# A change to a kernel

A Trainium2 kernel in raw Bass. Each change is traced through the code before it is run; then its result is given, and at the end why.

## The inputs

From the reference program:

~~~python
D_MODEL = 1024
BATCH = 1
SEQ = 256
DEPTH = 2
ATT_HEADS = 8
ATT_HEAD_DIM = 64
ATT_WIDTH = ATT_HEADS * ATT_HEAD_DIM
DILATED_PATTERNS = ((128, 1), (512, 4), (2048, 16))
ATT_BLOCK = 128
ROPE_THETA = 500000.0
ROPE_DIM = ATT_HEAD_DIM // 4
MLSTM_HEADS = 4
MLSTM_HEAD_DIM = 128
MLSTM_WIDTH = MLSTM_HEADS * MLSTM_HEAD_DIM
MLSTM_CHUNK = 64
CONV_WIDTH = 4
FORGET_BIAS = 3.0
D_FF = 4 * D_MODEL
NORM_EPS = 1e-6
COL_AQ = 0
COL_AK = COL_AQ + ATT_WIDTH
COL_AV = COL_AK + ATT_WIDTH
COL_MQ = COL_AV + ATT_WIDTH
COL_MK = COL_MQ + MLSTM_WIDTH
COL_MV = COL_MK + MLSTM_WIDTH
COL_MO = COL_MV + MLSTM_WIDTH
COL_MI = COL_MO + MLSTM_WIDTH
COL_MF = COL_MI + MLSTM_HEADS
COL_GA = COL_MF + MLSTM_HEADS
COL_GB = COL_GA + D_MODEL
D_IN = COL_GB + D_MODEL
N_BRANCH = 4
BRANCH_W = 256
GM_GROUPS = 4
GM_CHUNK = 128
GM_GD = BRANCH_W // GM_GROUPS
POOL_WINDOWS = (2, 4, 8, 16)
POOL_GD = BRANCH_W // len(POOL_WINDOWS)
ATT_HEADS_2 = 4
ATT_HD = BRANCH_W // ATT_HEADS_2
IDX_HD = 32
def setup_inputs(seed=0):
    out = dict(first_inputs(seed))
    for name, value in second_inputs(seed + 1).items():
        if name != "x":
            out[name + "_2"] = value
    return out
def setup_inputs(seed=0):
    import zlib
    import numpy as np
    out = dict(_drawn_inputs(seed))
    spreads = {}
    factors = {'gm_v_g_2': 3.214, 'conv_ln_b_2': 4.981, 'conv_b_2': 3.331, 'conv_ln_g_2': 2.841}
    for name, (base, spread) in spreads.items():
        noise = np.random.default_rng([zlib.crc32(name.encode()), seed]).standard_normal(out[name].shape)
        drawn = base * np.exp(spread * noise) if base else spread * noise
        out[name] = __import__('jax').numpy.asarray(drawn.astype(out[name].dtype))
    for name, factor in factors.items():
        out[name] = (out[name] * factor).astype(out[name].dtype)
    return out
~~~

## The kernel

This version passes the check below. Parts that the changes do not touch are left out, as marked.

~~~python
import math
from contextlib import ExitStack
import numpy as np
import concourse.bass as bass
from concourse import mybir
from concourse.alu_op_type import AluOpType as ALU
F32, F32R, I32 = mybir.dt.float32, mybir.dt.float32r, mybir.dt.int32
ACT = mybir.ActivationFunctionType
AX = mybir.AxisListType
P = 128
SEQ, DM, DEPTH = 256, 1024, 2
TT = SEQ // P
# ... lines 13 to 16 left out
NEG = -1e30
AH, AD = 8, 64
MH, MD = 4, 128
RH = 8
CONV = 4
CA = 63
FF_A = 16
BW, BH, BD = 256, 4, 64
# ... lines 25 to 27 left out
CB = 99
FF_B = 11
# ... lines 30 to 36 stand in the diff
CARRIED = {n: n for n in ("sc_done", "pT_done", "pT_ready", "pv_done", "max_ready", "exp_ready", "mix_ready", "mixH_ready",
                          "mix_split", "f_evicted")}
CARRIED.update(xT_done="qkT_done", uv_done="yaT_done", hT_done="hnT_done", rbc_done="nm_done", up0_done="s_done",
               xH_ready="qkF_ready", x_ready="ya_split", nH_ready="yaH_ready", n_ready="yb_split")
class Signal:
    def __init__(self, sem, per, start=0):
        self.sem, self.per, self.start = sem, per, start
    def at(self, layer, n):
        return layer * self.per + (self.start + n)
# ... lines 46 to 49 left out
        self.sem, self.per, self.n = sem, per, 0
    def one(self):
        self.n += 1
        return 1
    def at(self, layer, later=0):
        return layer * self.per + (self.n - later)
# ... lines 56 to 65 left out
def mid(ap, n):
    return ap.unsqueeze(1).broadcast_to([ap.shape[0], n, ap.shape[1]])
def last(ap, n):
    return ap.unsqueeze(len(ap.shape)).broadcast_to([*ap.shape, n])
def rsqrt(dve, ch, layer, y, v, t, done=None):
# ... lines 71 to 85 left out
        ins = dve.scalar_tensor_tensor(y, t, -1.5, y, ALU.add, ALU.mult)
# ... lines 87 to 96 left out
def split_low(k, dve, st, layer, c, trips=0):
    s = c % SLOTS
    dve.wait_ge(k.hi_ready, st.count(layer, c, trips))
    dve.tensor_tensor(k.w_lo[:, s, :], k.raw[:, s, :], k.w_hi[:, s, :].bitcast(F32),
                      ALU.subtract).then_inc(k.lo_ready, 1)
# ... lines 102 to 107 left out
    def upto(self, c):
        while self.next <= c:
            self.split(*self.args, self.next)
            self.next += 1
# ... lines 112 to 115 left out
def f_chunk(k, pe, c, banks, rows, act, pairs_ready=None, tiles=2):
    s = c % SLOTS
    hi = k.w_hi[:, s, :].rearrange("p (k n) -> p k n", k=8)
    lo = k.w_lo[:, s, :].rearrange("p (k n) -> p k n", k=8)
# ... lines 120 to 128 left out
def f_pair(k, pe, c, bank, ready=None):
    s = c % SLOTS
    hi = k.w_hi[:, s, :].rearrange("p (k n) -> p k n", k=8)
    lo = k.w_lo[:, s, :].rearrange("p (k n) -> p k n", k=8)
    for n in range(2):
        both = k.ps[:, bank + n, :].rearrange("p (a n) -> p a n", a=2)
        high = k.ps[:, bank + n, 0:SEQ]
# ... lines 136 to 148 left out
def t_last(k, pe, chunks, out, part_done=None):
    for tt in range(TT):
        for n, (c, act) in enumerate(chunks):
            s = c % SLOTS
            hi = k.w_hi[:, s, :].rearrange("p (k n) -> p k n", k=2)
            lo = k.w_lo[:, s, :].rearrange("p (k n) -> p k n", k=2)
# ... lines 155 to 165 left out
def t_chunk(k, pe, c, kts, cols, act, out, first, end, tile_done=None, between=None, part_done=None, enter=None):
# ... lines 167 to 169 left out
    lo = k.w_lo[:, s, :].rearrange("p (k n) -> p k n", k=len(kts))
# ... lines 171 to 197 left out
    ins = act.activation(k.w_hi[:, s, cols], k.raw[:, s, cols], ACT.Copy)
# ... lines 199 to 209 left out
    ins = dve.tensor_tensor(k.w_lo[:, s, cols], k.raw[:, s, cols], k.w_hi[:, s, cols].bitcast(F32), ALU.subtract)
# ... lines 211 to 266 left out
def low_of(k, dve, layer, stage, gain, high, dst, blocks=range(4)):
    for b in blocks:
        dve.wait_ge(k.aH_ready.sem, k.aH_ready.at(layer, 4 * stage + b + 1))
        for kk in range(2):
            kt = 2 * b + kk
            ins = dve.scalar_tensor_tensor(dst[:, kt, :], k.ps[:, 4 + b, kk * SEQ:(kk + 1) * SEQ],
                                           gain[:, kt:kt + 1], high[:, kt, :].bitcast(F32),
                                           ALU.mult, ALU.subtract)
# ... lines 275 to 277 left out
def first_block(nc, k, d, sems, block):
    with ExitStack() as ctx:
        def sb(name, shape, dt=F32):
            return ctx.enter_context(nc.sbuf_tensor(name, shape, dt))
        def sig(name, per, start=0):
            k.signals[name] = Signal(sems.enter_context(nc.semaphore("a_" + name)), per, start)
            return k.signals[name]
# ... lines 285 to 292 stand in the diff
        par = sb("a_par", [P, int(PA_END)])
# ... lines 294 to 296 left out
        angle = sb("angle", [P, 4, TT, RH])
        cos, sin = sb("cos", [P, TT, RH]), sb("sin", [P, TT, RH])
        R1 = sb("R1", [P, 8 * 3 * P])
        R2 = sb("R2", [P, 8 * 3 * P])
        R3 = sb("R3", [P, 8 * (SEQ + CONV - 1)])
        qk_tok = R1[:, 0:TT * 2 * AH * AD].rearrange("p (t h d) -> p t h d", t=TT, h=2 * AH)
        logit = [R1[:, 0:AH * P].rearrange("p (h n) -> p h n", h=AH),
                 R1[:, AH * P:3 * AH * P].rearrange("p (h n) -> p h n", h=AH)]
        qkF = R2[:, 0:8 * SEQ].rearrange("p (f n) -> p f n", f=8)
        pT = R2[:, :].rearrange("p (h b n) -> p h b n", h=AH, b=3)
        z_pad = R3[:, :].rearrange("p (f n) -> p f n", f=8)
        ml_w = [R3[:, 0:MH * SEQ].rearrange("p (h n) -> p h n", h=MH),
                R3[:, MH * SEQ:MH * (SEQ + P)].rearrange("p (h n) -> p h n", h=MH)]
        v_tok = sb("v_tok", [P, TT, AH, AD + 1])
        mv_tok = sb("mv_tok", [P, TT, MH, MD + 1])
        mqk = sb("mqk", [P, 8, SEQ])
        gates = sb("a_gates", [P, 16, SEQ])
        mo = sb("mo", [P, MH, SEQ])
        hn = sb("hn", [P, TT * MH * MD])
        ya = sb("ya", [P, TT * AH * AD])
        hn_v = hn[:, :].rearrange("p (t h d) -> p (t h) d", t=TT, h=MH)
        hn_t = hn[:, :].rearrange("p (t h d) -> p t h d", t=TT, h=MH)
# ... lines 319 to 322 left out
        g_rows = hn[0:MH, :].rearrange("p (a n) -> p a n", a=4)
        forget, fall = hn[32:32 + MH, 0:SEQ], hn[32:32 + MH, SEQ:2 * SEQ]
        ones = sb("ones", [P, SEQ])
        ml_cols = sb("ml_cols", [P, 2, TT, MH])
        exp_m = sb("exp_m", [P, TT, MH])
        small = sb("small", [P, 6, TT * MH])
        rmax = sb("rmax", [P, TT, AH])
        rsum = sb("rsum", [P, TT, AH])
# ... lines 331 to 355 left out
        t_evicted, f_evicted = sig("t_evicted", 4), sig("f_evicted", 14)
        qkT_done, qkF_ready = sig("qkT_done", 4), sig("qkF_ready", 4)
# ... lines 358 to 364 stand in the diff
        hn_ready, hnT_done, yb_ready, ybH_ready, yb_split = (
# ... lines 366 to 380 left out
        def _(pool):
# ... lines 382 to 385 left out
            pool.dma_start(consts[:, KA_ADD:KA_END], d.consts_a[:, KA_ADD:KA_END]).then_inc(const_loaded.sem, 16)
# ... lines 387 to 403 left out
            pool.dma_start(consts[:, KB_ADD:KB_END], d.consts_b[:, KB_ADD:KB_END]).then_inc(k.consts_b_loaded, 16)
        @block.sync
        def _(sp):
            sp.dma_start(pos_i[:, :], d.positions).then_inc(head_loaded.sem, 16)
            sp.dma_start(consts[:, 0:KA_ADD], d.consts_a[:, 0:KA_ADD]).then_inc(head_loaded.sem, 16)
# ... lines 409 to 422 left out
        def _(act):
# ... lines 424 to 428 left out
            for l in range(DEPTH):
                high = Splitter(split_high, k, act, st, l, 2 if l else 1)
# ... lines 431 to 438 left out
                if l == 0:
                    high.upto(1)
# ... lines 441 to 443 left out
                high.upto(2)
# ... lines 445 to 452 left out
                high.upto(8)
# ... lines 454 to 457 left out
                def conv_in(i):
                    high.upto(10 + i)
                    act.wait_ge(k.chunk_done, st.results(l, 8 + i))
                    for n in range(2):
                        f = 2 * i + n
                        ins = act.activation(z_pad[:, f, CONV - 1:], k.ps[:, i % 2, n * SEQ:(n + 1) * SEQ],
                                             ACT.Identity, bias=par[:, PA_BQK + f:PA_BQK + f + 1])
                    ins.then_inc(f_evicted.sem, 1)
                def conv_tanh(j):
                    act.wait_ge(conv_ready.sem, conv_ready.at(l, j + 1))
                    act.activation((hn, ya)[j][:, :], mqk[:, 4 * j:4 * j + 4, :].rearrange("p f n -> p (f n)"),
                                   ACT.Tanh, scale=0.5).then_inc(convt_ready.sem, 1)
# ... lines 470 to 472 left out
                conv_tanh(0)
                conv_in(3)
                high.upto(14)
                act.wait_ge(gate_ready.sem, gate_ready.at(l, 1))
# ... lines 477 to 490 stand in the diff
                        f = 2 * i + n
                        out = mo[:, f, :] if i < 2 else gates[:, f - 4, :]
# ... lines 493 to 504 stand in the diff
                        act.activation(ml_w[s][:, h, :], ml_w[s][:, h, :], ACT.Exp, bias=ml_cols[:, 0, s, h:h + 1])
                act.activation(exp_m[:, :, :], ml_cols[:, 1], ACT.Exp, scale=-1.0).then_inc(et_ready.sem, 1)
# ... lines 507 to 517 stand in the diff
                    for n, b in enumerate(((4, 5), (6, 7), (4, 5))[i]):
                        src = k.ps[:, b, :]
# ... lines 520 to 528 left out
                gate_in(5)
                weights_T(1)
                gate_in(6)
                weights_T(2)
# ... lines 533 to 543 stand in the diff
                    act.wait_ge(mix_ready.sem, mix_ready.at(l, i + 1))
                    act.activation(nH[:, 2 * i:2 * i + 2, :].rearrange("p f n -> p (f n)"), mixed[:, i % 2, :],
                                   ACT.Copy, scale=0.5).then_inc(mixH_ready.sem, 1)
                high.upto(FFC)
                square_sum(k, act, l, 1, 0, junk)
                high.upto(FFC + 1)
                high_of(k, act, l, 2, par[:, PA_MLP:PA_BQK], k.aH)
                square_sum(k, act, l, 1, 1, junk)
                high.upto(FFC + 2)
# ... lines 553 to 568 left out
        def _(dve):
            ch = Chain(k.pre_chain, 0)
            dve.memset(ones[:, :], 1.0).then_inc(k.pre_chain, 1)
            ch.n = 1
            dve.memset(v_tok[:, :, :, AD:AD + 1], 1.0).then_inc(ch.sem, ch.one())
# ... lines 574 to 577 left out
            dve.tensor_tensor(angle[:, 0], last(pos_f[:, :], RH), mid(freq, TT), ALU.mult).then_inc(ch.sem, ch.one())
# ... lines 579 to 585 left out
            c2 = float(np.float32(np.round((two_pi - c1) * 2 ** 21) / 2 ** 21))
            c3 = float(np.float32(two_pi - c1 - c2))
# ... lines 588 to 591 left out
            pi = float(np.nextafter(np.float32(math.pi), np.float32(0)))
# ... lines 593 to 600 left out
            dve.tensor_tensor(k.w_lo[:, 0, 0:CH // 2], k.raw[:, 0, 0:CH // 2], k.w_hi[:, 0, 0:CH // 2].bitcast(F32),
                              ALU.subtract).then_inc(half0_low.sem, 1)
            dve.wait_ge(k.x_loaded, 16 * TT)
            dve.sem_inc(k.x_new.sem, 2 * TT)
            for l in range(DEPTH):
# ... lines 606 to 611 left out
                if l == 0:
                    dve.wait_ge(k.hi_ready, st.count(0, 0))
                    dve.tensor_tensor(k.w_lo[:, 0, CH // 2:CH], k.raw[:, 0, CH // 2:CH], k.w_hi[:, 0, CH // 2:CH].bitcast(F32),
                                      ALU.subtract).then_inc(k.lo_ready, 1)
# ... lines 616 to 622 left out
                dve.memset(z_pad[:, :, 0:CONV - 1], 0.0).then_inc(ch.sem, ch.one())
# ... lines 624 to 628 left out
                for n in range(4):
                    dve.wait_ge(k.chunk_done, st.results(l, 2 * n + 1))
                    for tt in range(TT):
# ... lines 632 to 639 left out
                        elif n == 2:
                            dst, src = v_tok[:, tt, :, 0:AD], src.rearrange("p (h d) -> p h d", h=8)
# ... lines 642 to 647 left out
                    if n == 1:
                        dve.wait_ge(trig_ready.sem, trig_ready.at(0, 2))
                        dve.wait_ge(t_evicted.sem, t_evicted.at(l, 2))
                        tmp = hn[:, :].rearrange("p (a t h r) -> p a t h r", a=4, t=TT, h=2 * AH)
                        for tt in range(TT):
                            q1, q2 = qk_tok[:, tt, :, 0:RH], qk_tok[:, tt, :, RH:2 * RH]
                            cs, sn = mid(cos[:, tt, :], 2 * AH), mid(sin[:, tt, :], 2 * AH)
# ... lines 655 to 657 left out
                            dve.tensor_tensor(q1, tmp[:, 0, tt], tmp[:, 1, tt], ALU.subtract).then_inc(ch.sem, ch.one())
                            ins = dve.tensor_tensor(q2, tmp[:, 2, tt], tmp[:, 3, tt], ALU.add)
                            if tt == 0:
# ... lines 661 to 670 stand in the diff
                            if t == 0:
                                ins = dve.tensor_scalar(mqk[:, f, :], z, w, par[:, PA_CB + f:PA_CB + f + 1],
                                                        ALU.mult, ALU.add)
                            else:
                                ins = dve.scalar_tensor_tensor(mqk[:, f, :], z, w, mqk[:, f, :], ALU.mult, ALU.add)
                            if t < CONV - 1 or f < 4 * j + 3:
# ... lines 677 to 683 stand in the diff
                    dve.scalar_tensor_tensor(v, (hn, ya)[j][:, :], 1.0, v, ALU.add, ALU.mult).then_inc(mqk_ready.sem, 1)
                conv(0)
                low.upto(12)
                conv_silu(0)
                low.upto(13)
                b_row, a_row, negM, m_row = (g_rows[:, i, :] for i in range(4))
                dve.wait_ge(mqk_ready.sem, mqk_ready.at(l, 1))
                dve.wait_ge(k.chunk_done, st.results(l, 12))
                dve.tensor_scalar(a_row, k.ps[0:MH, 2, 0:SEQ], par[0:MH, PA_MG:PA_END], None, ALU.add).then_inc(ch.sem, ch.one())
                dve.tensor_scalar(forget, k.ps[32:32 + MH, 2, 0:SEQ], par[32:32 + MH, PA_MG:PA_END], None, ALU.add)\
                   .then_inc(ch.sem, ch.one())
# ... lines 695 to 701 stand in the diff
                    lo, banks = (0, slice(2, 4)) if qt == 0 else (P, slice(4, 8))
                    src = k.ps[:, banks, :].rearrange("p b (h n) -> p (b h) n", n=n)
                    dve.tensor_tensor(logit[qt], src, mid(att_add[:, lo:lo + n], AH), ALU.add).then_inc(logit_ready.sem, 1)
                def row_max(qt):
                    dve.wait_ge(logit_ready.sem, logit_ready.at(l, 2 - qt))
# ... lines 707 to 745 stand in the diff
                dve.scalar_tensor_tensor(ml_w[0], k.ps[:, 2:4, :].rearrange("p b (h n) -> p (b h) n", n=SEQ),
# ... lines 747 to 752 stand in the diff
                den_t = den.rearrange("p (t h) -> p t h", t=TT)
# ... lines 754 to 756 left out
                sq = R3[:, 0:TT * MH * MD].rearrange("p (g d) -> p g d", d=MD)
# ... lines 758 to 777 left out
                dve.wait_ge(f_evicted.sem, f_evicted.at(l, 6))
# ... lines 779 to 782 left out
                for h in range(MH):
# ... lines 784 to 788 left out
                for qt in range(TT):
                    for par_ in range(2):
                        src = k.ps[:, 4 + 2 * qt + par_, 0:4 * (AD + 1)].rearrange("p (j d) -> p j d", j=4)
                        dve.reciprocal(rsum[:, qt, 4 * par_:4 * par_ + 4], src[:, :, AD]).then_inc(ch.sem, ch.one())
                dve.wait_ge(ch.sem, ch.at(l))
                for qt in range(TT):
                    for par_ in range(2):
                        src = k.ps[:, 4 + 2 * qt + par_, 0:4 * (AD + 1)].rearrange("p (j d) -> p j d", j=4)
                        ins = dve.tensor_tensor(ya_v[:, qt, :, par_, :], src[:, :, 0:AD],
                                                last(rsum[:, qt, 4 * par_:4 * par_ + 4], AD), ALU.mult)
# ... lines 799 to 801 left out
                dve.tensor_tensor(yL[:, 4:8, :].rearrange("p f n -> p (f n)"), hn[:, :],
                                  yH[:, 4:8, :].rearrange("p f n -> p (f n)").bitcast(F32), ALU.subtract).then_inc(yb_split.sem, 1)
                low.upto(23)
                dve.wait_ge(yaH_ready.sem, yaH_ready.at(l, 1))
                dve.tensor_tensor(yL[:, 0:4, :].rearrange("p f n -> p (f n)"),
                                  k.ps[:, 4:6, :].rearrange("p b n -> p (b n)"),
                                  yH[:, 0:4, :].rearrange("p f n -> p (f n)").bitcast(F32), ALU.subtract).then_inc(ya_split.sem, 1)
                low.upto(24)
                dve.wait_ge(f_evicted.sem, f_evicted.at(l, 14))
# ... lines 811 to 817 stand in the diff
                                                   1.0, k.ps[:, b + 1, :], ALU.add, ALU.mult).then_inc(ch.sem, ch.one())
# ... lines 819 to 821 left out
                    dve.scalar_tensor_tensor(nL[:, 2 * i:2 * i + 2, :].rearrange("p f n -> p (f n)"), mixed[:, i % 2, :], 0.5,
                                             nH[:, 2 * i:2 * i + 2, :].rearrange("p f n -> p (f n)").bitcast(F32),
                                             ALU.mult, ALU.subtract).then_inc(mix_split.sem, 1)
# ... lines 825 to 833 left out
                def unit(j, lows, trips=0, q=0):
# ... lines 835 to 842 left out
                    dve.tensor_tensor(hidL[:, j % 3, :], r, hidH[:, j % 3, :].bitcast(F32), ALU.subtract)\
# ... lines 844 to 862 left out
        def _(pe):
# ... lines 864 to 866 left out
            for l in range(DEPTH):
# ... lines 868 to 899 left out
                def feature(i, c):
                    pe.wait_ge(k.lo_ready, st.count(l, c))
                    if i >= 2:
                        pe.wait_ge(f_evicted.sem, f_evicted.at(l, i - 1))
# ... lines 904 to 914 left out
                for qt in (1, 0):
                    n = (qt + 1) * P
                    for h in range(AH):
# ... lines 918 to 922 left out
                        rows_ = slice(e * AD, (e + 1) * AD)
                        ins = pe.matmul(out, qkF[rows_, j, qt * P:(qt + 1) * P], qkF[rows_, 4 + j, 0:n],
                                        start=True, stop=True)
                    ins.then_inc(sc_done.sem, 1)
                feature(5, 14)
                pe.wait_ge(rows_ready.sem, rows_ready.at(l, 1))
                pe.wait_ge(logit_ready.sem, logit_ready.at(l, 1))
                for h in range(MH):
                    pe.matmul(k.ps[:, 4 + h // 2, (h % 2) * SEQ:(h % 2 + 1) * SEQ], sel[:, h, :], g_rows[:, 2, :],
                              start=True, stop=True)
                for i, row in enumerate((1, 3)):
                    for tt in range(TT):
                        ins = pe.transpose(k.ps[:, 6, (2 * i + tt) * MH:(2 * i + tt + 1) * MH], g_rows[:, row, tt * P:(tt + 1) * P], k.ident[0:MH, 0:MH])
# ... lines 936 to 942 stand in the diff
                for h in range(MH):
# ... lines 944 to 948 left out
                for h in range(MH):
# ... lines 950 to 955 left out
                def weights_T(i):
                    for n, b in enumerate(((4, 5), (6, 7), (4, 5))[i]):
                        for s in range(4):
                            if i < 2:
                                h, kb = 4 * i + 2 * n + s // 2, s % 2
                                src = logit[1][:, h, kb * P:(kb + 1) * P]
                            else:
# ... lines 963 to 969 stand in the diff
                weights_T(1)
                for h in range(MH):
                    for tt in range(TT):
# ... lines 973 to 979 stand in the diff
                pe.wait_ge(pT_ready.sem, pT_ready.at(l, 3))
                for qt in range(TT):
                    for h in range(AH):
                        j, e = head_slot(h)
                        out = k.ps[:, 4 + 2 * qt + e, j * (AD + 1):(j + 1) * (AD + 1)]
# ... lines 985 to 994 left out
                for i in range(4):
                    c = 23 + i
                    pe.wait_ge(k.lo_ready, st.count(l, c))
# ... lines 998 to 1007 stand in the diff
                    c = 27 + i
# ... lines 1009 to 1036 left out
(PB_N1, PB_NM, PB_N2, PB_DW, PB_CB, PB_LG, PB_LB, PB_PS, PB_GB, PB_WI, PB_WS, PB_PW, PB_FW, PB_END) = np.cumsum(
# ... lines 1038 to 1042 left out
TAKEN = float(np.float32(-3.3e38))
DVE_B = 109
POOL_B = 63
def second_block(nc, k, d, sems, block):
    with ExitStack() as ctx:
        def sb(name, shape, dt=F32):
            return ctx.enter_context(nc.sbuf_tensor(name, shape, dt))
        def sig(name, per, start=0):
            if name in CARRIED:
                s = k.signals[CARRIED[name]]
                return Signal(s.sem, per, s.at(DEPTH, 0) + start)
            return Signal(sems.enter_context(nc.semaphore("b_" + name)), per, start)
        st = Stream(DEPTH * CA, CB)
        consts = k.consts
        k.ident = consts[:, KB_ID:KB_ADD]
        reach = consts[:, KB_ADD:KB_CNT]
        inv_count = consts[:, KB_CNT:KB_TRI].rearrange("p (f n) -> p f n", f=2)
        tri = consts[:, KB_TRI:KB_ONE]
        ones = consts[:, KB_ONE:KB_END]
# ... lines 1062 to 1081 left out
        logit = rel
# ... lines 1083 to 1144 left out
        f_evicted, hc_ready, conv_done, pool_ready, taps_ready, conv_rest = (
# ... lines 1146 to 1151 left out
        sc_done, l_ready, max_ready, exp_ready = sig("sc_done", 2), sig("l_ready", 2), sig("max_ready", 2), sig("exp_ready", 2)
# ... lines 1153 to 1178 left out
        def norm_gain(n):
            lo = (PB_N1, PB_NM, PB_N2)[n]
# ... lines 1181 to 1184 left out
        def _(pool):
# ... lines 1186 to 1188 left out
            for h in range(BH):
                j, e = head_slot(h)
                for qt in range(TT):
                    n = (qt + 1) * P
                    lo = 0 if qt == 0 else P
                    skew = bass.AP(tensor=d.bias_line.tensor, offset=h * 2 * SEQ + SEQ - 1 - qt * P,
                                   ap=[[BH * 2 * SEQ - 1, P], [1, n]])
                    pool.dma_start(bias[:, 2 * e + j, lo:lo + n], skew).then_inc(bias_moved.sem, 16)
# ... lines 1197 to 1215 left out
            for l in range(DEPTH):
# ... lines 1217 to 1227 left out
                taps = par[:, PB_DW:PB_CB]
                pool.tensor_scalar(taps, taps, 0.5, None, ALU.mult).then_inc(taps_ready.sem, 1)
# ... lines 1230 to 1261 left out
                pool.wait_ge(f_evicted.sem, f_evicted.at(l, 3))
                N = POOL_PAD + SEQ
                add = lambda o, a, s, lo: pool.tensor_tensor(o[:, :, lo:N], a[:, :, lo:N], a[:, :, lo - s:N - s], ALU.add).then_inc(ch.sem, ch.one())
# ... lines 1265 to 1280 left out
                pool.tensor_tensor(pooled[:, :, :], pooled[:, :, :], pz[:, :, POOL_PAD:], ALU.subtract).then_inc(pool_ready.sem, 1)
# ... lines 1282 to 1314 left out
        def _(act):
# ... lines 1316 to 1379 left out
            for l in range(DEPTH):
                high = Splitter(split_high, k, act, st, l, AHEAD_HIGH)
# ... lines 1382 to 1426 left out
                ins.then_inc(f_evicted.sem, 1)
# ... lines 1428 to 1431 left out
                act.activation(flat(conv_y[:, :, :]), k.ps[:, 0, :], ACT.Tanh, scale=0.5).then_inc(f_evicted.sem, 1)
                high.upto(M0 + 7)
                act.wait_ge(k.chunk_done, st.results(l, M0 + 5))
                act.activation(pz[:, :, POOL_PAD:], k.ps[:, 3, :].rearrange("p (f n) -> p f n", f=2), ACT.Copy)\
                   .then_inc(f_evicted.sem, 1)
                high.upto(M0 + 8)
                act.wait_ge(k.chunk_done, st.results(l, M0 + 6))
                act.activation(flat(idxF[:, :, :]), k.ps[:, 0, :], ACT.Copy).then_inc(f_evicted.sem, 1)
# ... lines 1440 to 1442 left out
                for i in range(2):
                    act.wait_ge(k.chunk_done, st.results(l, M0 + 7 + i))
                    act.activation(flat(qkF[:, 2 * i:2 * i + 2, :]), k.ps[:, 1 - i, :], ACT.Copy).then_inc(f_evicted.sem, 1)
# ... lines 1446 to 1451 left out
                def gate_in(i):
                    act.wait_ge(k.chunk_done, st.results(l, G0 + i))
                    act.activation(flat(gates[:, 2 * i:2 * i + 2, :]), k.ps[:, (i + 1) % 2, :], ACT.Tanh, scale=0.5)\
                       .then_inc(f_evicted.sem, 1)
                    high.upto(G0 + i + 3)
                def soft(qt):
                    act.wait_ge(max_ready.sem, max_ready.at(l, 2 - qt))
                    n, lo = (P, 0) if qt == 0 else (2 * P, P)
                    for h in range(BH):
                        ins = act.activation(logit[:, h, lo:lo + n], logit[:, h, lo:lo + n], ACT.Exp,
                                             bias=rmax[:, qt, h:h + 1])
                    ins.then_inc(exp_ready.sem, 1)
# ... lines 1464 to 1524 left out
        def _(dve):
# ... lines 1526 to 1590 left out
            def mlp(l, low, f):
# ... lines 1592 to 1608 left out
                def scale(j, trips=0, q=0):
# ... lines 1610 to 1613 left out
                    dve.tensor_tensor(r, r, mid(r_rows, 2), ALU.mult).then_inc(scaled_ready.sem, 1)
# ... lines 1615 to 1644 left out
            for l in range(DEPTH):
# ... lines 1646 to 1661 left out
                dve.tensor_tensor(wi_lo, wi, wi_hi.bitcast(F32), ALU.subtract).then_inc(wi_split.sem, 1)
# ... lines 1663 to 1680 left out
                dve.tensor_tensor(ws, ws, mid(tri, 4), ALU.mult).then_inc(ch.sem, ch.one())
                dve.wait_ge(vss_ready.sem, vss_ready.at(l, 2))
                dve.tensor_scalar(vstat[:, 1, :], vstat[:, 0, :], 0.5 / BW, 0.5 * EPS, ALU.mult, ALU.add).then_inc(ch.sem, ch.one())
# ... lines 1684 to 1698 left out
                dve.wait_ge(f_evicted.sem, f_evicted.at(l, 2))
# ... lines 1700 to 1745 left out
                def logits(qt):
                    dve.wait_ge(sc_done.sem, sc_done.at(l, 2 - qt))
# ... lines 1748 to 1776 left out
                dve.tensor_scalar(keep[:, :], score[:, :], TAKEN, -NEG, ALU.is_equal, ALU.mult).then_inc(ch.sem, ch.one())
                dve.wait_ge(ch.sem, ch.at(l))
                dve.scalar_tensor_tensor(keep[:, :], keep[:, :], NEG, reach, ALU.add, ALU.add).then_inc(ch.sem, ch.one())
                dve.wait_ge(ch.sem, ch.at(l))
                dve.wait_ge(l_ready.sem, l_ready.at(l, 2))
                for qt, cols in ((1, slice(P, 3 * P)), (0, slice(0, P))):
                    v = logit[:, :, cols]
                    dve.tensor_tensor(v, v, mid(keep[:, cols], BH), ALU.add).then_inc(ch.sem, ch.one())
# ... lines 1785 to 1787 left out
                    dve.tensor_scalar(rmax[:, qt, :], rmax[:, qt, :], -1.0, None, ALU.mult).then_inc(max_ready.sem, 1)
# ... lines 1789 to 1811 left out
                dve.tensor_scalar(cstat[:, 0, :], cstat[:, 0, :], -1.0 / BW, None, ALU.mult).then_inc(ch.sem, ch.one())
# ... lines 1813 to 1820 left out
                dve.tensor_scalar(cstat[:, 1, :], cstat[:, 1, :], 0.5 / BW, 0.5 * EPS, ALU.mult, ALU.add).then_inc(ch.sem, ch.one())
# ... lines 1822 to 1834 left out
                dve.scalar_tensor_tensor(flat(yL[:, 6:8, :]), flat(conv_y[:, :, :]), 0.5, flat(yH[:, 6:8, :]).bitcast(F32),
                                         ALU.mult, ALU.subtract).then_inc(y3_split.sem, 1)
# ... lines 1837 to 1845 left out
                dve.wait_ge(f_evicted.sem, f_evicted.at(l, 22))
# ... lines 1847 to 1881 left out
        def _(pe):
# ... lines 1883 to 1893 left out
            def mlp(l, f):
                n = 2 * f
                base0 = (l * 2 + f) * FF_B
                def up_first(c, bank, tt, kts):
                    s = c % SLOTS
                    hi = k.w_hi[:, s, :].rearrange("p (k n) -> p k n", k=8)
                    lo = k.w_lo[:, s, :].rearrange("p (k n) -> p k n", k=8)
# ... lines 1901 to 1958 left out
            for l in range(DEPTH):
                mlp(l, 0)
                def uv_part(half, tt, kts):
                    s = (M0 + half) % SLOTS
                    hi = k.w_hi[:, s, :].rearrange("p (k n) -> p k n", k=4)
                    lo = k.w_lo[:, s, :].rearrange("p (k n) -> p k n", k=4)
# ... lines 1965 to 1999 left out
                def feature(i):
# ... lines 2001 to 2003 left out
                    elif i == 4:
                        pe.wait_ge(f_evicted.sem, f_evicted.at(l, 1))
                    elif i == 6 or i > 7:
                        pe.wait_ge(f_evicted.sem, f_evicted.at(l, i - 4))
# ... lines 2008 to 2034 left out
                pe.wait_ge(f_evicted.sem, f_evicted.at(l, 3))
                to_features(3, y0).then_inc(y0T_done.sem, 1)
                feature(7)
                pe.wait_ge(f_evicted.sem, f_evicted.at(l, 4))
# ... lines 2039 to 2046 left out
                def scores(qt):
# ... lines 2048 to 2053 left out
                    ins.then_inc(sc_done.sem, 1)
                pe.wait_ge(f_evicted.sem, f_evicted.at(l, 6))
# ... lines 2056 to 2062 left out
                pe.wait_ge(exp_ready.sem, exp_ready.at(l, 2))
# ... lines 2064 to 2084 left out
                for tt in range(TT):
                    for f in range(2):
                        ins = pe.transpose(k.ps[:, 6, tt * BW + f * P:tt * BW + (f + 1) * P], conv_y[:, f, tt * P:(tt + 1) * P], k.ident)
# ... lines 2088 to 2104 left out
                for i in range(4):
# ... lines 2106 to 2111 left out
                    if i == 1:
                        pe.wait_ge(f_evicted.sem, f_evicted.at(l, 22))
# ... lines 2114 to 2125 left out
def tensors(nc, k, ctx):
    def sb(name, shape, dt=F32):
        return ctx.enter_context(nc.sbuf_tensor(name, shape, dt))
# ... lines 2129 to 2131 left out
    k.w_hi, k.w_lo = sb("w_hi", [P, SLOTS, CH], F32R), sb("w_lo", [P, SLOTS, CH], F32R)
    k.x = sb("x", [P, TT, DM])
# ... lines 2134 to 2140 stand in the diff
    k.x_loaded = ctx.enter_context(nc.semaphore("x_loaded"))
    k.pre_chain = ctx.enter_context(nc.semaphore("pre_chain"))
# ... lines 2143 to 2147 left out
def constants_a():
    c = np.zeros((P, KA_END), np.float32)
    t, s = np.arange(SEQ)[:, None], np.arange(SEQ)[None, :]
# ... lines 2151 to 2160 stand in the diff
        c[h, KA_SEL + h * P:KA_SEL + (h + 1) * P] = 1.0
    c[:, KA_FREQ:KA_ADD] = (np.float64(500000.0) ** (-np.arange(0, 2 * RH, 2) / (2 * RH))).astype(np.float32)
# ... lines 2163 to 2170 left out
def pack_first(a, l):
    w, b = a["w_in"][l], a["b_in"][l]
    chunks = []
    for lo in (0, 512, 1024, 2560):
        chunks += t_pack(w[:, lo:lo + 512], 512)
    chunks += f_pack(w[:, 1536:2560])
    gate = np.zeros((P, CH), np.float32)
    gate_b = np.zeros((P, 1), np.float32)
    for lo in (0, 1):
        cols = slice(3584 + lo * MH, 3584 + (lo + 1) * MH)
        gate.reshape(P, 8, 256)[:, :, 32 * lo:32 * lo + MH] = w[:, cols].reshape(8, P, MH).transpose(1, 0, 2)
        gate_b[32 * lo:32 * lo + MH, 0] = b[cols]
# ... lines 2183 to 2195 left out
def constants_b():
    c = np.zeros((P, KB_END), np.float32)
    c[:, KB_ID:KB_ADD] = np.eye(P)
    dist = np.arange(SEQ)[:, None] - np.arange(SEQ)[None, :]
    reach = np.where(dist >= 0, 0.0, OUT_OF_REACH).astype(np.float32)
# ... lines 2201 to 2205 left out
    c[:, KB_TRI:KB_ONE] = np.triu(np.ones((P, P)))
    c[:, KB_ONE:KB_END] = 1.0
    return c
def hot_distances():
    n = np.arange(SEQ)
    large = 16 + (np.log(np.maximum(n, 1) / 16) / math.log(8) * 16).astype(np.int64)
# ... lines 2212 to 2284 left out
~~~

## The check

Each version is built for the chip and then run in the instruction-level simulator with its race detector on. The run must end, and the outputs must be finite and agree with the reference within bounds. A version can fail by a data race, a semaphore race, a deadlock, NaN or inf, wrong values, a read of memory that it has not written, or a refusal by the build. The simulator fills memory that was never written with NaN and refuses most reads of bytes that still belong to an earlier tile.

## Change 1, to the kernel above

~~~diff
--- before.py
+++ after.py
@@ -30,7 +30,7 @@
 NBR = 4
 PA_NORM, PA_MLP, PA_BQK, PA_BMO, PA_BG, PA_CW, PA_CB, PA_MN, PA_MG, PA_END = np.cumsum([0, 8, 8, 8, 4, 16, 32, 8, 4, 1])
 ROWS_A = 4 * 512 + 8
-KA_ID, KA_FREQ, KA_ADD, KA_MULT, KA_CAUS, KA_SEL, KA_END = np.cumsum([0, P, RH, 3 * P, 3 * P, 3 * P, MH * P])
+KA_ID, KA_FREQ, KA_ADD, KA_CAUS, KA_SEL, KA_END = np.cumsum([0, P, RH, 3 * P, 3 * P, MH * P])
 KB_ID, KB_ADD, KB_CNT, KB_TRI, KB_ONE, KB_END = np.cumsum([0, P, 3 * P, 2 * SEQ, P, P])
 AHEAD_HIGH, AHEAD_LOW = 2, 1
 DVE_A = 112
@@ -285,8 +285,7 @@
         st = Stream(0, CA)
         consts = k.consts
         k.ident = consts[:, KA_ID:KA_FREQ]
-        att_add = consts[:, KA_ADD:KA_MULT]
-        att_mult = consts[:, KA_MULT:KA_CAUS]
+        att_add = consts[:, KA_ADD:KA_CAUS]
         ml_add = consts[:, KA_CAUS:KA_SEL]
         sel = consts[0:MH, KA_SEL:KA_END].rearrange("p (h n) -> p h n", h=MH)
         freq = consts[:, KA_FREQ:KA_ADD]
@@ -358,7 +357,7 @@
         conv_ready, convt_ready, mqk_ready = sig("conv_ready", 2), sig("convt_ready", 2), sig("mqk_ready", 2)
         gate_ready, gexp_ready = sig("gate_ready", 1), sig("gexp_ready", 2)
         logit_ready = sig("logit_ready", 2)
-        sc_done, max_ready, exp_ready, p_ready = sig("sc_done", 2), sig("max_ready", 2), sig("exp_ready", 2), sig("p_ready", 2)
+        sc_done, max_ready, exp_ready = sig("sc_done", 2), sig("max_ready", 2), sig("exp_ready", 2)
         rows_ready, nm_done, epre_ready, et_ready = (
             sig("rows_ready", 1), sig("nm_done", 1), sig("epre_ready", 1), sig("et_ready", 1))
         s_done, wt_ready, num_done, num_copied = sig("s_done", 1), sig("wt_ready", 1), sig("num_done", 1), sig("num_copied", 1)
@@ -477,14 +476,13 @@
                 act.activation(fall, fall, ACT.Exp, scale=-1.0).then_inc(gexp_ready.sem, 1)
                 act.wait_ge(gexp_ready.sem, gexp_ready.at(l, 1))
                 act.activation(fall, fall, ACT.Ln, bias=1.0).then_inc(gexp_ready.sem, 1)
-                conv_tanh(1)
                 def soft(qt):
                     act.wait_ge(max_ready.sem, max_ready.at(l, 2 - qt))
                     for h in range(AH):
                         ins = act.activation(logit[qt][:, h, :], logit[qt][:, h, :], ACT.Exp,
                                              bias=rmax[:, qt, h:h + 1], scale=AD ** -0.5)
                     ins.then_inc(exp_ready.sem, 1)
-                def gate_in(i):
+                def gate_in(i, ahead=True):
                     c = 13 + i
                     act.wait_ge(k.chunk_done, st.results(l, c))
                     for n in range(2):
@@ -493,12 +491,12 @@
                         ins = act.activation(out, k.ps[:, i % 2, n * SEQ:(n + 1) * SEQ], ACT.Tanh,
                                              bias=par[:, PA_BMO + f:PA_BMO + f + 1], scale=0.5)
                     ins.then_inc(f_evicted.sem, 1)
-                    high.upto(c + 3)
+                    if ahead:
+                        high.upto(c + 3)
                 high.upto(15)
                 gate_in(0)
-                soft(1)
                 gate_in(1)
-                soft(0)
+                conv_tanh(1)
                 act.wait_ge(epre_ready.sem, epre_ready.at(l, 1))
                 for s in range(TT):
                     for h in range(MH):
@@ -507,11 +505,13 @@
                 if l == 1:
                     act.wait_ge(k.bias_moved, 16)
                 gate_in(2)
+                soft(1)
                 gate_in(3)
                 act.wait_ge(num_done.sem, num_done.at(l, 1))
                 for tt in range(TT):
                     act.activation(hn_t[:, tt, 0:3, :], three(tt)[:, :, 0:MD], ACT.Copy)
                 act.activation(hn_t[:, :, 3, :], fourth[:, :, 0:MD], ACT.Copy).then_inc(num_copied.sem, 1)
+                soft(0)
                 gate_in(4)
                 def weights_T(i):
                     act.wait_ge(pT_done.sem, pT_done.at(l, i + 1))
@@ -533,11 +533,12 @@
                 gate_in(7)
                 act.wait_ge(yb_ready.sem, yb_ready.at(l, 1))
                 act.activation(yH[:, 4:8, :].rearrange("p f n -> p (f n)"), hn[:, :], ACT.Copy).then_inc(ybH_ready.sem, 1)
-                gate_in(8)
+                gate_in(8, False)
                 act.wait_ge(yaT_done.sem, yaT_done.at(l, 1))
                 for b in range(2):
                     ins = act.activation(yH[:, 2 * b:2 * b + 2, :].rearrange("p f n -> p (f n)"), k.ps[:, 4 + b, :], ACT.Copy)
                 ins.then_inc(yaH_ready.sem, 1)
+                high.upto(24)
                 gate_in(9)
                 for i in range(4):
                     high.upto(26 + i)
@@ -661,10 +662,11 @@
                                 ins.then_inc(ch.sem, ch.one())
                         ins.then_inc(rope_ready.sem, 1)
                     low.upto(2 * n + 5)
-                def conv(j):
-                    dve.wait_ge(f_evicted.sem, f_evicted.at(l, 2 * j + 2))
+                def conv(j, taps=range(CONV)):
+                    if 0 in taps:
+                        dve.wait_ge(f_evicted.sem, f_evicted.at(l, 2 * j + 2))
                     dve.wait_ge(ch.sem, ch.at(l))
-                    for t in range(CONV):
+                    for t in taps:
                         for f in range(4 * j, 4 * j + 4):
                             w = par[:, PA_CW + 8 * t + f:PA_CW + 8 * t + f + 1]
                             z = z_pad[:, f, t:t + SEQ]
@@ -677,7 +679,8 @@
                                 ins.then_inc(ch.sem, ch.one())
                         if t < CONV - 1:
                             dve.wait_ge(ch.sem, ch.at(l))
-                    ins.then_inc(conv_ready.sem, 1)
+                    if CONV - 1 in taps:
+                        ins.then_inc(conv_ready.sem, 1)
                 def conv_silu(j):
                     dve.wait_ge(convt_ready.sem, convt_ready.at(l, j + 1))
                     v = mqk[:, 4 * j:4 * j + 4, :].rearrange("p f n -> p (f n)")
@@ -695,7 +698,20 @@
                 dve.wait_ge(ch.sem, ch.at(l))
                 dve.scalar_tensor_tensor(fall, forget, -1.0, forget, ALU.mult, ALU.max).then_inc(gate_ready.sem, 1)
                 low.upto(14)
-                conv(1)
+                one4 = ones[0:MH, :]
+                dve.wait_ge(gexp_ready.sem, gexp_ready.at(l, 2))
+                dve.scalar_tensor_tensor(b_row, forget, 0.0, fall, ALU.min, ALU.subtract).then_inc(ch.sem, ch.one())
+                dve.wait_ge(ch.sem, ch.at(l))
+                dve.tensor_tensor_scan(b_row, one4, b_row, 0.0, ALU.mult, ALU.add).then_inc(ch.sem, ch.one())
+                dve.wait_ge(ch.sem, ch.at(l))
+                dve.tensor_tensor(a_row, a_row, b_row, ALU.subtract).then_inc(ch.sem, ch.one())
+                dve.wait_ge(ch.sem, ch.at(l))
+                dve.tensor_tensor_scan(m_row, a_row, a_row, 0.0, ALU.max, ALU.max).then_inc(ch.sem, ch.one())
+                dve.wait_ge(ch.sem, ch.at(l))
+                dve.tensor_scalar(negM, m_row, -1.0, None, ALU.mult).then_inc(ch.sem, ch.one())
+                dve.wait_ge(ch.sem, ch.at(l))
+                dve.tensor_tensor(m_row, m_row, b_row, ALU.add).then_inc(rows_ready.sem, 1)
+                conv(1, range(1))
                 def masked(qt):
                     dve.wait_ge(sc_done.sem, sc_done.at(l, 2 - qt))
                     n = (qt + 1) * P
@@ -707,39 +723,20 @@
                     dve.tensor_reduce(rmax[:, qt, :], logit[qt], AX.X, ALU.max).then_inc(ch.sem, ch.one())
                     dve.wait_ge(ch.sem, ch.at(l))
                     dve.tensor_scalar(rmax[:, qt, :], rmax[:, qt, :], -(AD ** -0.5), None, ALU.mult).then_inc(max_ready.sem, 1)
-                def patterns(qt):
-                    dve.wait_ge(exp_ready.sem, exp_ready.at(l, 2 - qt))
-                    lo, n = (0, P) if qt == 0 else (P, 2 * P)
-                    dve.tensor_tensor(logit[qt], logit[qt], mid(att_mult[:, lo:lo + n], AH), ALU.mult).then_inc(p_ready.sem, 1)
                 dve.wait_ge(const_loaded.sem, const_loaded.at(0, 16))
                 masked(1)
-                one4 = ones[0:MH, :]
-                dve.wait_ge(gexp_ready.sem, gexp_ready.at(l, 2))
-                dve.scalar_tensor_tensor(b_row, forget, 0.0, fall, ALU.min, ALU.subtract).then_inc(ch.sem, ch.one())
-                dve.wait_ge(ch.sem, ch.at(l))
-                dve.tensor_tensor_scan(b_row, one4, b_row, 0.0, ALU.mult, ALU.add).then_inc(ch.sem, ch.one())
-                dve.wait_ge(ch.sem, ch.at(l))
-                dve.tensor_tensor(a_row, a_row, b_row, ALU.subtract).then_inc(ch.sem, ch.one())
-                dve.wait_ge(ch.sem, ch.at(l))
-                dve.tensor_tensor_scan(m_row, a_row, a_row, 0.0, ALU.max, ALU.max).then_inc(ch.sem, ch.one())
-                dve.wait_ge(ch.sem, ch.at(l))
-                dve.tensor_scalar(negM, m_row, -1.0, None, ALU.mult).then_inc(ch.sem, ch.one())
-                dve.wait_ge(ch.sem, ch.at(l))
-                dve.tensor_tensor(m_row, m_row, b_row, ALU.add).then_inc(rows_ready.sem, 1)
+                masked(0)
                 low.upto(15)
-                row_max(1)
-                masked(0)
-                row_max(0)
-                conv_silu(1)
-                low.upto(16)
-                patterns(1)
+                conv(1, range(1, CONV))
+                dve.wait_ge(conv_ready.sem, conv_ready.at(l, 2))
                 dve.wait_ge(nm_done.sem, nm_done.at(l, 1))
                 src = k.ps[:, 4:6, :].rearrange("p b (h n) -> p (b h) n", n=SEQ)
                 dve.tensor_copy(ml_cols[:, :, :, :].rearrange("p a t h -> p (a t h)"), k.ps[:, 6, 0:2 * TT * MH]).then_inc(ch.sem, ch.one())
                 dve.tensor_tensor(ml_w[0], src, mid(ml_add[:, 0:SEQ], MH), ALU.add).then_inc(ch.sem, ch.one())
                 dve.tensor_tensor(ml_w[1], src[:, :, P:SEQ], mid(ml_add[:, SEQ:SEQ + P], MH), ALU.add).then_inc(epre_ready.sem, 1)
-                patterns(0)
-                low.upto(17)
+                conv_silu(1)
+                low.upto(16)
+                row_max(1)
                 dve.wait_ge(s_done.sem, s_done.at(l, 1))
                 dve.wait_ge(et_ready.sem, et_ready.at(l, 1))
                 scale = MD ** -0.5 / 4
@@ -747,6 +744,8 @@
                                                scale, ml_w[0], ALU.mult, ALU.mult).then_inc(ch.sem, ch.one())
                 dve.scalar_tensor_tensor(ml_w[1], k.ps[:, 7, :].rearrange("p (h n) -> p h n", n=P),
                                          scale, ml_w[1], ALU.mult, ALU.mult).then_inc(wt_ready.sem, 1)
+                low.upto(17)
+                row_max(0)
                 low.upto(18)
                 dve.wait_ge(num_copied.sem, num_copied.at(l, 1))
                 den, r, q_, v_, s_, y_ = (small[:, i, :] for i in range(6))
@@ -811,7 +810,7 @@
                 for i in range(4):
                     low.upto(min(24 + i + 1, FFC))
                     dve.wait_ge(k.chunk_done, st.results(l, 23 + i))
-                    b = 2 * (i % 2)
+                    b = 2 * ((i + 1) % 2)
                     dve.scalar_tensor_tensor(mix_t, gates[:, 2 * i:2 * i + 2, :].rearrange("p f n -> p (f n)"),
                                                    1.0, k.ps[:, b, :], ALU.add, ALU.mult).then_inc(ch.sem, ch.one())
                     dve.scalar_tensor_tensor(mixed[:, i % 2, :], gates[:, 8 + 2 * i:10 + 2 * i, :].rearrange("p f n -> p (f n)"),
@@ -936,7 +935,7 @@
                 ins.then_inc(nm_done.sem, 1)
                 feature(6, 15)
                 pe.wait_ge(mqk_ready.sem, mqk_ready.at(l, 2))
-                pe.wait_ge(max_ready.sem, max_ready.at(l, 2))
+                pe.wait_ge(logit_ready.sem, logit_ready.at(l, 2))
                 for h in range(MH):
                     pe.matmul(k.ps[:, 2 + h // 2, (h % 2) * SEQ:(h % 2 + 1) * SEQ], mqk[:, 4 + h, 0:P], mqk[:, h, :],
                               start=True, stop=True)
@@ -963,7 +962,7 @@
                                 src = logit[0][:, 4 * n + s, :]
                             ins = pe.transpose(k.ps[:, b, s * P:(s + 1) * P], src, k.ident)
                     ins.then_inc(pT_done.sem, 1)
-                pe.wait_ge(p_ready.sem, p_ready.at(l, 1))
+                pe.wait_ge(exp_ready.sem, exp_ready.at(l, 1))
                 weights_T(0)
                 feature(9, 18)
                 pe.wait_ge(hn_ready.sem, hn_ready.at(l, 1))
@@ -973,7 +972,7 @@
                         ins = pe.transpose(k.ps[:, 2 + h // 2, (h % 2) * SEQ + tt * P:(h % 2) * SEQ + (tt + 1) * P], hn_v[:, tt * MH + h, :], k.ident)
                 ins.then_inc(hnT_done.sem, 1)
                 feature(10, 19)
-                pe.wait_ge(p_ready.sem, p_ready.at(l, 2))
+                pe.wait_ge(exp_ready.sem, exp_ready.at(l, 2))
                 pe.wait_ge(pT_ready.sem, pT_ready.at(l, 1))
                 weights_T(2)
                 feature(11, 20)
@@ -998,10 +997,11 @@
                     if i == 0:
                         pe.wait_ge(yb_split.sem, yb_split.at(l, 1))
                         pe.wait_ge(ya_split.sem, ya_split.at(l, 1))
+                    if i == 1:
                         pe.wait_ge(f_evicted.sem, f_evicted.at(l, 14))
                     if i >= 2:
                         pe.wait_ge(mix_ready.sem, mix_ready.at(l, i - 1))
-                    b = 2 * (i % 2)
+                    b = 2 * ((i + 1) % 2)
                     f_chunk(k, pe, c, [b, b + 1], [range(4), range(4, 8)], aop)
                 t_out = lambda tt, h: k.ps[:, 4 + 2 * tt + h, :]
                 for i in range(4):
@@ -2134,7 +2134,7 @@
     k.a = sb("a", [P, 2, KT, SEQ], F32R)
     k.aH, k.aL = k.a[:, 0], k.a[:, 1]
     k.mixH, k.mixL = sb("mixH", [P, 8 * SEQ], F32R), sb("mixL", [P, 8 * SEQ], F32R)
-    k.consts = sb("consts", [P, int(max(KA_END, KB_END))])
+    k.consts = sb("consts", [P, int(max(KA_END, KB_END + BW + TT * P))])
     k.rows = sb("rows", [P, ROWS_A])
     k.par_b = k.rows[:, ROWS_A - int(PB_END):ROWS_A]
     k.ss, k.var, k.rstd, k.tmp = (sb(n, [P, 8]) for n in ("ss", "var", "rstd", "tmp"))
@@ -2151,10 +2151,9 @@
     dist = t - s
     mult = sum(((dist >= 0) & (dist % r == 0) & (dist // r <= w // r)).astype(np.float32)
                for w, r in ((128, 1), (512, 4), (2048, 16)))
-    add = np.where(mult > 0, 0.0, NEG).astype(np.float32)
+    add = np.where(mult > 0, np.log(np.maximum(mult, 1).astype(np.float64)) * AD ** 0.5, NEG).astype(np.float32)
     c[:, KA_ID:KA_FREQ] = np.eye(P)
-    for lo, m in ((KA_ADD, add), (KA_MULT, mult)):
-        c[:, lo:lo + P], c[:, lo + P:lo + 3 * P] = m[:P, :P], m[P:]
+    c[:, KA_ADD:KA_ADD + P], c[:, KA_ADD + P:KA_CAUS] = add[:P, :P], add[P:]
     causal = np.where(dist >= 0, 0.0, NEG).astype(np.float32).T
     c[:, KA_CAUS:KA_CAUS + SEQ], c[:, KA_CAUS + SEQ:KA_SEL] = causal[:P], causal[P:, P:]
     for h in range(MH):
~~~

### Trace

1. The hunks in order.
 - The `KA_` offsets lose `KA_MULT`; `att_mult` goes and `p_ready` goes.
 - ACT: `conv_tanh(1)` moves after `gate_in(1)`. `soft(1)` moves after `gate_in(2)`, and `soft(0)` after the `num_copied` copies. `gate_in(8, False)` defers `high.upto(24)` until after `yaH_ready`.
 - DVE: `conv` takes a tap range; the gate-row chain precedes `conv(1, range(1))`. `masked(0)` follows `masked(1)` directly, `patterns` is removed, and `row_max` and `low.upto(16/17)` move.
 - Mix: banks swap to `2 * ((i + 1) % 2)` on DVE and PE, and the `f_evicted` 14 wait on PE moves to `i == 1`.
 - PE: `max_ready` 2 becomes `logit_ready` 2; `p_ready` becomes `exp_ready`.
 - Host: the `consts` size and the contents of `add` change.

2. Constants. `KA_END` is 128+8+384+384+512 = 1416, and `KB_END` is 128+384+512+128+128 = 1280. The buffer becomes max(1416, 1280+256+256) = 1792, formerly 1800, so SBUF does not grow. `c[:, KA_ADD + P:KA_CAUS]` is columns 264 to 520, 256 wide, and `add[P:]` is 128 by 256. The shapes fit.

3. Does the overlay of the second constants now hit live data? `sel` moves from 1288.. to 904..1416, so the load up to column 1280 now covers most of it. The waits of that DMA are left out. The old `att_mult` at 520..904 also lay under the load and was read by `patterns(0)`, which DVE issued after `nm_done`. A wait that made that read safe therefore came after PE had finished the `sel` matmuls. The same wait would cover `ml_add`, provided it hangs on a later DVE event such as `wt_ready`. The printed lines show no hazard.

4. Arithmetic. ACT computes `Exp` with `scale=AD ** -0.5`, and the table holds log(mult)·8. So exp((s + 8·log m)/8 − max) equals m·exp(s/8 − max). The max is taken over the same biased logits, so no term exceeds 1. Masked entries are −1e30/8, which give 0. The ones column of `v_tok` sums the same weights. This is equivalent to multiplying after the exponential.

5. Chain count against `DVE_A = 112`. `patterns` counted on `p_ready`, not on `ch`. The row chain keeps its five `ch.one()`. Split `conv(1)` gives 4 (t=0) + 4 + 4 + 3 = 15, the same as unsplit, and `conv_ready` is incremented only when tap 3 is present. The total is unchanged.

6. Split convolution. Tap 0 waits `f_evicted` 4, then writes `mqk` 4..7, and the `t < CONV - 1` branch waits `ch`. Taps 1..3 begin with another `ch` wait. `ml_w[1]` is `R3[1024:1536]`, overlapping `z_pad` f=4 and 5. Could it be written while taps still read? The added `dve.wait_ge(conv_ready.sem, conv_ready.at(l, 2))` stands before both `ml_w` writes and closes it.

7. Row chain. `a_row`, `forget` and `fall` are written before `gate_ready`. ACT does Exp and Ln, and DVE waits `gexp_ready` 2. DVE's `low.upto(14)` before that wait needs high 14, which ACT issues before its `gate_ready` wait. No cycle forms. Each dependent row step has its `ch` wait.

8. Banks 2 to 7. `masked(1)` reads banks 4..7 and `masked(0)` reads 2,3. PE writes 4,5,6 after `logit_ready` 1, and 2,3 after `logit_ready` 2. The removed `max_ready` 2 stood after these reads, and PE needs only the PSUM reads finished. `row_max` reads SBUF.

9. `p_ready` to `exp_ready`. `weights_T(0)` transposes `logit[1]`, which ACT's `soft(1)` wrote last. `weights_T(2)` reads `logit[0]`, last written by `soft(0)`. In both cases the new wait names the last writer. Does losing `p_ready` expose banks 4,5, which DVE reads for `ml_w`? `p_ready` 1 came from `patterns(1)`, before that read, so it never guarded them; the numerator's waits are left out.

10. Deadlock walk, ACT against DVE against PE.
 - ACT `gate_in(0)` needs chunk 13; `gate_in(1)` needs chunk 14, whose low half DVE splits before the row chain.
 - DVE passes `masked(1)` and `masked(0)` on `sc_done` 1 and 2. `low.upto(15)` uses `high.upto(15)`, issued before `gate_in(0)`. `conv_ready` 2 frees ACT's `conv_tanh(1)`.
 - DVE waits `nm_done`; PE needs `rows_ready` and `logit_ready` 1, both already issued. `epre_ready` frees ACT. `conv_silu(1)` waits `convt_ready` 2, which ACT posts before its `epre_ready` wait.
 - `low.upto(16)` uses high 16 from `gate_in(0)`. `row_max(1)` posts `max_ready` 1.
 - `s_done` needs chunk 15 (`f_evicted` 5 = `gate_in(0)`), `mqk_ready` 2 and `logit_ready` 2, all available. `et_ready` precedes `gate_in(2)`.

11. Second half of that walk. `low.upto(17)` now follows `wt_ready`. It would block only if PE needed low 17 before `s_done`; where chunk 17 is issued is left out. `feature(9, 18)` follows `weights_T(0)`, so chunk 17 lies earlier, and its `feature(8)` wait is `f_evicted` 7, `gate_in(2)`. ACT reaches that after `epre_ready`, independently of `s_done`, so the printed text leaves the position open but suggests the later place. `soft(1)` has `max_ready` 1. `soft(0)` waits `max_ready` 2, posted by `row_max(0)` before DVE's `num_copied` wait, so ACT is not held. `weights_T(2)` then has `exp_ready` 2.

12. Mix banks. i=0 uses 2,3; i=1 uses 0,1; i=2 uses 2,3; i=3 uses 0,1. `gate_in(8)` and `gate_in(9)` read banks 0 and 1, and PE's `f_evicted` 14 wait at i=1 covers both. Banks 2,3 last held the `hn` transposes; DVE reads them before producing `yb`, and PE waits `yb_split` at i=0. For i=2, `mix_ready` 1 says DVE has read trip 0's banks 2,3; for i=3, `mix_ready` 2 covers 0,1. DVE's expression for `b` is identical.

13. Deferred high 24. DVE does `low.upto(23)`, waits `yaH_ready`, then `low.upto(24)`. High 23 came from `gate_in(7)`. ACT posts `yaH_ready` before high 24, and PE's first mix chunk is 23. `gate_in(9)` then takes chunk 22 and posts `f_evicted` 14. No cycle appears.

14. Forecast. No fault is found. The riskiest new access is mix chunk 0 writing banks 2,3 ahead of `f_evicted` 14, closed by `pe.wait_ge(yb_split.sem, yb_split.at(l, 1))`. Residual doubt lies in the unprinted place of chunk 17 and the waits of the constants load. A pass is expected.

Verdict before the run: it passes the check (chance of passing: 86 in 100).

### Result

The version passed the check. It also gave the right result on a Trainium2 chip.

## Why change 1 passed

A near version failed with a data race:

~~~text
RaceCondition: Single-core race (core 0)
WRITE(R3) without proper synchronization with prior op READ(R3) which is DVE instruction #124, but this WRITE is only synchronized with DVE instructions through #123.
[cut]
~~~

From that version to this one:

~~~diff
--- before.py
+++ after.py
@@ -729,4 +729,5 @@
                 low.upto(15)
                 conv(1, range(1, CONV))
+                dve.wait_ge(conv_ready.sem, conv_ready.at(l, 2))
                 dve.wait_ge(nm_done.sem, nm_done.at(l, 1))
                 src = k.ps[:, 4:6, :].rearrange("p b (h n) -> p (b h) n", n=SEQ)
~~~

The place most easily broken is region `R3`, which holds both `z_pad` and the `ml_w` tiles. `ml_w[1]` is `R3` columns 1024 to 1535; `z_pad` row f=4 is columns 1036 to 1294 and f=5 is 1295 to 1553. The last tap (t=3) of `conv(1, range(1, CONV))` reads those rows, and `conv` waits on `ch` after a tap only `if t < CONV - 1`, so t=3 ends unwaited. Next DVE writes `ml_w`, and the `nm_done` wait does not order the t=3 reads.

The added `dve.wait_ge(conv_ready.sem, conv_ready.at(l, 2))` orders them: the increment sits on the t=3, f=7 instruction, the last of the convolution's instructions in the in-order Vector queue.

Before change 1, `conv_silu(1)` stood ahead of the `ml_w` writes. It waits for `convt_ready`, which ACT posts only after waiting for `conv_ready`.

The near version lacks only the new line, and the message reports a `WRITE(R3)` against `READ(R3)` by DVE #124, synchronized through #123. The pair is likely the write of `ml_w[1]` and the t=3 read of f=4, since `ml_w[0]` ends at column 1023. The rule, from the message, for these two instructions: the later write on the same engine needs a wait or an explicit drain covering the earlier read. Whether the near version harms a chip is not run; this version was right on one.

The trace in hindsight. Step 6 decided it: it found the overlap of `ml_w[1]` with `z_pad` and quoted the wait that the near version lacks. Step 6 leaves unsaid that the increment on f=7 must also cover f=4 to 6. Step 14 ranked mix chunk 0 as riskier than this reuse.

Steps 3 (wait of the constants load), 9 (numerator's waits), 11 (place of chunk 17) and 12 (DVE reading banks 2 and 3 before `yb`) rest on left-out lines. The pass shows no race or hang from them in the simulator, and the chip run gave the right result.

To carry over. When a Vector-engine block is moved, check which waits in it had also ordered earlier reads of a region that later code overwrites, and look for a replacement wait on the last of those reads, even when reader and writer share the engine.
